# A change to a kernel

A Trainium2 kernel in raw Bass for eight cores. Each change is traced through the code before it is run; then its result is given, and at the end why.

## The inputs

From the reference program:

~~~python
D_MODEL = 1024
BATCH = 16
SEQ = 256
DEPTH = 1
DEC_BATCH = 2
DEC_SEQ = 1024
PAST_LEN = 512
GRID_W = 64
ML_HEADS = 4
ML_HEAD_DIM = D_MODEL // ML_HEADS
ML_WIDTH = ML_HEADS * ML_HEAD_DIM
DA_HEADS = 8
DA_HEAD_DIM = D_MODEL // (2 * DA_HEADS)
DA_V_DIM = 2 * DA_HEAD_DIM
DA_QK_WIDTH = 2 * DA_HEADS * DA_HEAD_DIM
DA_WIDTH = DA_HEADS * DA_V_DIM
D_FF = 2816
N_MOD = 9
N_GATE_COLS = 4 * ML_HEADS
CHUNK = 128
Q_BLOCK = 128
ROPE_BASE = 10000.0
EPS = 1e-6
IN_SIZES = (ML_WIDTH, ML_WIDTH, ML_WIDTH, ML_WIDTH, N_GATE_COLS,
            DA_QK_WIDTH, DA_QK_WIDTH, DA_WIDTH, D_MODEL, D_MODEL)
D_IN = 4 * ML_WIDTH + N_GATE_COLS + 2 * DA_QK_WIDTH + DA_WIDTH + 2 * D_MODEL
def setup_inputs(seed: int = 0) -> dict:
    key = jax.random.key(seed)
    ks = iter(jax.random.split(key, 48))
    nrm = lambda shape, s: jax.random.normal(next(ks), shape, jnp.float32) * s
    D, F = D_MODEL, D_FF
    i_b = nrm((DEPTH, 2, 1, ML_HEADS), 0.1)
    f_b = jnp.linspace(3.0, 6.0, ML_HEADS) + nrm((DEPTH, 2, 1, ML_HEADS), 0.1)
    return {
        'x_prompt': nrm((BATCH, SEQ, D), 1.0),
        'x_sample': nrm((DEC_BATCH, DEC_SEQ, D), 1.0),
        'c': nrm((DEC_BATCH, D), 1.0),
        'cache_k': nrm((DEC_BATCH, DEPTH, PAST_LEN, DA_HEADS, 2, DA_HEAD_DIM), 1.0),
        'cache_v': nrm((DEC_BATCH, DEPTH, PAST_LEN, DA_HEADS, DA_V_DIM), 1.0),
        'state_C': nrm((DEC_BATCH, DEPTH, 2, ML_HEADS, ML_HEAD_DIM, ML_HEAD_DIM), 0.05),
        'state_n': nrm((DEC_BATCH, DEPTH, 2, ML_HEADS, ML_HEAD_DIM), 0.1),
        'state_m': nrm((DEC_BATCH, DEPTH, 2, ML_HEADS), 1.0),
        'c_ctx': nrm((D,), 1.0),
        'w_ada': nrm((DEPTH, D, N_MOD * D), 0.5 * D ** -0.5),
        'b_ada': nrm((DEPTH, N_MOD * D), 0.02),
        'g_norm': 1.0 + nrm((DEPTH, 3, D), 0.05),
        'ffn1_w1': nrm((DEPTH, D, F), D ** -0.5),
        'ffn1_w3': nrm((DEPTH, D, F), D ** -0.5),
        'ffn1_w2': nrm((DEPTH, F, D), F ** -0.5),
        'ffn2_w1': nrm((DEPTH, D, F), D ** -0.5),
        'ffn2_w3': nrm((DEPTH, D, F), D ** -0.5),
        'ffn2_w2': nrm((DEPTH, F, D), F ** -0.5),
        'w_in': nrm((DEPTH, D, D_IN), D ** -0.5),
        'b_gate': jnp.concatenate([i_b, f_b], axis=2).reshape(DEPTH, N_GATE_COLS),
        'g_qn': 1.0 + nrm((DEPTH, DA_HEAD_DIM), 0.05),
        'g_kn': 1.0 + nrm((DEPTH, DA_HEAD_DIM), 0.05),
        'lam_q1': nrm((DEPTH, DA_HEAD_DIM), 0.1),
        'lam_k1': nrm((DEPTH, DA_HEAD_DIM), 0.1),
        'lam_q2': nrm((DEPTH, DA_HEAD_DIM), 0.1),
        'lam_k2': nrm((DEPTH, DA_HEAD_DIM), 0.1),
        'g_sub': 1.0 + nrm((DEPTH, DA_V_DIM), 0.05),
        'g_mh': 1.0 + nrm((DEPTH, ML_HEADS, ML_HEAD_DIM), 0.05),
        'w_br_m': nrm((DEPTH, ML_WIDTH, D), ML_WIDTH ** -0.5),
        'w_br_d': nrm((DEPTH, DA_WIDTH, D), DA_WIDTH ** -0.5),
        'w_out': nrm((DEPTH, D, D), D ** -0.5),
    }
~~~

## The kernel

This version passes the check below. Parts that the changes do not touch are left out, as marked.

~~~python
import math
from contextlib import ExitStack
import numpy as np
import concourse.bass as bass
import concourse.mybir as mybir
from concourse.bass_utils import run_bass_kernel_spmd
F32 = mybir.dt.float32
BF16 = mybir.dt.bfloat16
AF = mybir.ActivationFunctionType
ALU = mybir.AluOpType
AX = mybir.AxisListType
D = 1024
KC = 8
# ... lines 14 to 39 left out
def declare(nc):
    I, O = {}, {}
# ... lines 42 to 52 left out
    ):
        I[name] = nc.dram_tensor(name, list(shape), F32, kind="ExternalInput").ap()
# ... lines 55 to 57 left out
    ):
        O[name] = nc.dram_tensor(name, list(shape), F32, kind="ExternalOutput").ap()
    return I, O
def allocate(nc, st):
    T = NS()
    def sb(name, shape, dt=F32, stack=st):
        return stack.enter_context(nc.sbuf_tensor(name, list(shape), dt))
    T.ps = [st.enter_context(nc.psum_tensor("ps%d" % i, [128, 512], F32)) for i in range(6)]
    T.pst = [st.enter_context(nc.psum_tensor("pst%d" % i, [128, 1024], BF16)) for i in range(2)]
    for nm in ("idf", "onesf"):
        T.__setattr__(nm, sb(nm, [128, 128]))
    T.idb = sb("idb", [128, 128], BF16)
    T.onesb = sb("onesb", [128, 128], BF16)
    T.mneg = [sb("mneg%d" % d, [128, 128], BF16) for d in range(2)]
    T.eps = sb("epst", [128, 1])
    T.ring = [sb("wring%d" % i, [128, 4096], BF16) for i in range(4)]
    T.stage = [sb("stage%d" % i, [128, D]) for i in range(2)]
    T.sqb = [sb("nm_sqb%d" % i, [128, 1024], BF16) for i in range(4)]
    T.rstd = [sb("nm_rstd%d" % i, [128, 512]) for i in range(2)]
    T.hh = sb("hh", [128, 3, KC, 512], BF16)
    T.x0 = sb("x0", [128, KC, 512])
    T.x1 = sb("x1", [128, KC, 256])
    T.silu_c = sb("silu_c", [128, 16], BF16)
    T.craw = sb("craw", [128, 16])
    T.bada = sb("bada", [128, 72])
    T.gnorm = sb("gnorm", [128, 24])
    T.mods = sb("mods", [128, 72, 2])
    T.modA = sb("modA", [128, 3, KC, 2])
    T.modB = sb("modB", [128, 3, KC, 2])
    T.modG = sb("modG", [128, 3, KC, 2])
    T.perm = sb("a_perm", [128, 128], BF16)
    T.blk = sb("a_blk", [128, 128], BF16)
    T.arena = sb("arena", [128, 106176 // 4])
    def at(off, shape, dt=F32, parts=128):
        n = math.prod(shape)
        w = n if dt == F32 else n // 2
        v = T.arena[0:parts, off // 4:off // 4 + w]
        if dt != F32:
            v = v.bitcast(dt)
        if len(shape) == 1:
            return v
        names = " ".join("abc"[:len(shape)])
        return v.rearrange("p (%s) -> p %s" % (names, names), **dict(zip("abc", shape)))
# ... lines 101 to 109 stand in the diff
    T.mh = [NS(), NS()]
    for B, qk, tk in zip(T.mh, (24576, 43008), (30720, 64000)):
# ... lines 112 to 116 left out
    T.nu = [at(49152 + 512 * i, [256], BF16, 64) for i in range(3)]
    T.colo = at(50688, [7, 64])
    T.colx = at(52480, [7, 64])
    T.Cb = [at(54272 + 1032 * d, [2, 258], BF16) for d in range(2)]
    T.ibc = [at(56336 + 512 * d, [256], BF16) for d in range(2)]
    T.qi = [at(57360 + 1024 * d, [2, 256], BF16) for d in range(2)]
    T.C0 = [at(59408 + 2048 * d, [2, 256]) for d in range(2)]
    T.gmh = at(63504, [8])
    T.n0 = at(63536, [16])
    T.gb = at(63600, [2], F32, 64)
    T.m0s = at(63608, [1], F32, 64)
    T.g1 = at(63616, [12], F32, 64)
    T.nn = at(63664, [32])
    T.r4 = at(63792, [3, 8])
    T.ss = at(63888, [2, 8])
    T.wg = at(64000, [6, KC, 64], BF16)
    T.gmu = at(70144, [1 + 2 * 768], F32, 64)
    T.FX = [at(76296 + 5120 * i, [512 + 768], F32, 64) for i in range(3)]
    T.FO = [at(91656 + 1536 * i, [128 + 256], F32, 64) for i in range(3)]
    T.CO = [at(96264 + 2048 * i, [128 + 256 + 128], F32, 64) for i in range(3)]
    T.WX, T.WO = T.FX[1], T.FX[2]
    T.Dm = [at(76288 + 4608 * i, [6, 384], BF16) for i in range(2)]
    T.kw = [at(85504 + 2048 * u, [2, 2, 256], BF16) for u in range(2)]
    T.sT = [at(89600 + 1536 * u, [2, 384], BF16) for u in range(3)]
    T.h = at(94208, [3, 512])
    T.hn = at(100352, [3, 512], BF16)
    T.junk = at(103424, [256], BF16)
    T.tf = T.rstd
    T.Co = [T.stage[i // 2][:, (i % 2) * 512:(i % 2 + 1) * 512] for i in range(4)]
    T.kcol = [at(104416 + 64 * i, [16]) for i in range(2)]
    T.lamt = at(104544, [4, 64])
    T.lsc = at(105568, [4])
    T.gat = at(105584, [3])
    T.lnq = at(105596, [1])
    T.ra = at(105600, [3, 8])
    T.ss2 = at(105696, [2, 8])
    T.sq = {"q0": T.sqb[0][:, 0:512], "k0": T.sqb[0][:, 512:1024], "k1": T.sqb[1][:, 0:512], "k2": T.sqb[1][:, 512:1024],
            "q1": T.sqb[2][:, 0:256]}
    T.xg = {"q1": T.sqb[2][:, 256:512], "k1": T.sqb[3][:, 0:512], "k2": T.sqb[3][:, 512:1024]}
    T.vst = [at(30816 + 2048 * i, [2, 256]) for i in range(2)]
    T.xraw = [at(34912 + 2048 * i, [512]) for i in range(2)]
    T.v2 = [at(off, [12, 2, 130], BF16) for off in (24576, 43008)]
    T.qT = [at(off, [NOWN], BF16) for off in (39008, 40544)]
    T.kT = [at(off, [1536], BF16) for off in (94688, 82144)]
    T.attT = at(12288, [KC, NOWN], BF16)
    T.Es = at(49248, [2, 12, 256], BF16)
    T.Ep = [at(61536 + 2048 * u, [2, 2, 256], BF16) for u in range(2)]
    T.ckT = at(65632, [8, 512], BF16)
    T.cv = at(73824, [4, 8, 130], BF16)
    T.kn = [at(85216 + 2048 * i, [512]) for i in range(2)]
    T.o = at(89312, [3, 256])
    T.t = [at(92384 + 1024 * i, [256]) for i in range(2)]
    T.ob = at(97760, [3, 256], BF16)
    T.rs = {"q0": at(99296, [512]), "k0": at(101344, [512]), "q1": at(103392, [256])}
    T.cos, T.sin = T.stage
    T.ta, T.tb = T.rstd
    T.mgw = [at(off, [4096], BF16) for off in (24576, 32768, 61440, 69632)]
    T.wow = [at(off, [4096], BF16) for off in (77824, 86016)]
    T.t2 = at(40960, [512])
    T.yT = at(43008, [KC, NOWN], BF16)
    T.sg = [at(55296 + 2048 * i, [512]) for i in range(2)]
    T.t1 = at(59392, [512])
    T.w2f = at(61120, [4 * NFF * 256], BF16)
    return T
def semaphores(nc, st):
    S = NS()
    for nm in (
        "pconst", "vconst",
        "ad_in", "ad_si", "ada", "mod", "ad_mm", "ad_ev", "ad_tr", "ad_md",
        "nsq", "nss", "nrt", "nrx", "hh",
        "h1", "h3", "sil", "mul", "o", "res",
        "g_in", "g_wg", "g_pad", "g_nb", "gp", "g_ex", "g_ax", "g_wx", "g_lo", "g_ao", "g_wo", "g_nu", "g_tx", "g_to", "g_cx", "g_co",
        "g_st",
        "pj", "pa", "pv",
        "x", "xa", "xv", "dn", "s", "sd",
        "qi",
        "av", "rr", "tf", "nb", "hr", "hn",
        "a_in", "a_rp", "a_ck", "a_one", "a_lam", "a_lame", "sqa", "sqp", "sa", "sr", "rs", "qk", "kb", "vb", "sc", "ex", "ao", "od", "ar", "ob",
        "g4", "sgm", "y", "wo", "x2",
        "yst",
# ... lines 197 to 200 left out
    S.xld = many("xld", 3)
    S.aw = many("awl", 2)
    S.wr = many("wr", 4)
    S.w2 = many("w2d", 4)
    S.mgw = many("mgw", 4)
    S.wow = many("wow", 2)
    S.nvs = many("nvs", 2)
    S.nks = many("nks", 2)
    S.cl = many("cl", 2)
    S.aw0 = many("aw0", 4)
    S.cst = many("cst", 4)
# ... lines 212 to 267 left out
def core_tokens(h):
    D = lambda u: [("D", u, h, 0), ("D", u, h, 1)]
    ST = lambda u: [("ST", u, h, 0), ("ST", u, h, 1)]
    return ([("PF", h, 0)] + D(0) + [("S", 0, h), ("KT", 0, h), ("PF", h, 1)] + D(1) + [("S", 1, h), ("AV", 0, h), ("KT", 1, h)]
            + ST(0) + [("SQ", 0, h)] + D(2) + [("IB", h, 0), ("IB", h, 1), ("S", 2, h), ("AV", 1, h)] + ST(1)
            + [("SQ", 1, h), ("AV", 2, h)])
def weave(core, fills):
# ... lines 275 to 278 left out
            k += 1
        out.append(t)
# ... lines 281 to 287 stand in the diff
    out = [q[0], kk[0], q[1], ("MS", h, "q0"), kk[1], ("MS", h, "k0"), kk[2], ("MS", h, "q1"), ("KC", h), v[0], ("PM", h, "q1"), v[1],
           ("PM", h, "k1"), v[2], ("PM", h, "k2")]
    return [t for t in out if t]
# ... lines 291 to 298 left out
def mixer_order():
    F = lambda us: [("F",) + u for u in us]
    o = [("F", "o", c, g) for c in range(8) for g in range(2)]
    out = o[:8] + [("GPX",), ("GPO",)] + o[8:] + F(of_head(0, "qkv")) + F(of_head(1, "qk")) + [("GTX",), ("GTO",)] + F(of_head(0, "x"))
    q0, k0, _ = attn_fills(0)
    first = [("F", "av", 0, i) for i in range(6)] + q0 + k0
    rest = [F(of_head(1, "vx")), F(of_head(2, "qkvx")), F(of_head(3, "qkvx")), first]
    for h in range(4):
        core = core_tokens(h)
        if h:
# ... lines 309 to 315 stand in the diff
ORDER = mixer_order()
FILLS = [t[1:] for t in ORDER if t[0] == "F"]
XTOK = [t for t in ORDER if t[0] in ("D", "IB", "KT", "PF", "ST", "TR", "MS", "PM", "KC", "TA")]
DTOK = [t for t in ORDER if t[0] in ("PF", "ST", "AV")]
STOK = [t for t in ORDER if t[0] == "S"]
ATOK = [t for t in ORDER if t[0] == "AV"]
STTOK = [t for t in ORDER if t[0] == "ST"]
SCTOK = [t for t in ORDER if t[0] == "SC"]
AOTOK = [t for t in ORDER if t[0] == "AO"]
MSTOK = [t for t in ORDER if t[0] == "MS"]
SQTOK = [[t for t in FILLS if t[0] in ("aq", "ak") and (t[2] == 0) == p] for p in (False, True)]
QKTOK = [t for t in ORDER if t[0] == "PM" or t[0] == "MS" and t[2] != "q1"]
PVTOK = [t for t in FILLS if t[0] == "av" and t[2] < 2]
# ... lines 329 to 332 left out
def qk_count(h, kind):
    return QKTOK.index(("PM" if kind in ("q1", "k1", "k2") else "MS", h, kind)) + 1
def fill_engine(u):
    if u[0] == "av":
# ... lines 337 to 343 left out
    if u[0] == "v":
        return "A"
    return "A" if u[2] % 2 else "V"
def x_engine(t):
    return "A" if t[0] in ("D", "IB", "ST", "MS", "KC") else "V"
def counted(tokens, engine):
    n, out = {"A": 0, "V": 0}, {}
    for t in tokens:
        e = engine(t)
        n[e] += 1
        out[t] = (e, n[e])
    return out
FILL_AT = counted(FILLS, fill_engine)
X_AT = counted(XTOK, x_engine)
def unit_tokens(u):
    if u[0] == "ak":
        return 512 * u[2], 512
# ... lines 361 to 380 left out
        self.I, self.O = declare(nc)
        self.T = allocate(nc, st)
        self.S = semaphores(nc, st)
# ... lines 384 to 386 left out
def sp_program(k):
    nc, T, S, I, O = k.nc, k.T, k.S, k.I, k.O
    Y = nc.sync
    Y.dma_start(out=T.craw[:], in_=I["cv"]).then_inc(S.ad_in, 16)
    Y.dma_start(out=T.bada[:], in_=I["b_ada"]).then_inc(S.ad_in, 16)
    Y.dma_start(out=T.gnorm[:], in_=I["g_norm"]).then_inc(S.ad_in, 16)
    c0 = 0
    for g in range(3):
# ... lines 395 to 413 stand in the diff
            Y.dma_start(out=O["nm"][:, d, :], in_=T.g1[32 * d:32 * d + 8, 5:6]).then_inc(S.g_st, 16)
    for t in ORDER:
        if t[0] == "PF" and t[1] < 3:
            h, d = t[1], t[2]
            Y.wait_ge(S.xv, X_AT[t][1])
            Y.dma_start(out=T.C0[d][:], in_=I["sC"][d, h + 1].rearrange("(dc p) v -> p dc v", p=128)).then_inc(S.cl[d], 16)
        elif t[0] == "ST":
            u, h, d = t[1:]
            i = STTOK.index(t)
            e, n = X_AT[t]
            Y.wait_ge(S.xa, n)
            Y.dma_start(out=O["nC"][u, d, h].rearrange("(dc p) v -> p dc v", p=128), in_=T.Co[i % 4].rearrange("p (c v) -> p c v", c=2)).then_inc(S.cst[i % 4], 16)
            if t == STTOK[-1]:
                Y.wait_ge(S.dn, DTOK.index(t) + 1)
                Y.dma_start(out=O["nnT"], in_=T.nn[:]).then_inc(S.g_st, 16)
                for j in range(4):
                    Y.wait_ge(S.cst[j], 64)
                Y.dma_start(out=T.cos[:], in_=I["rope"][0]).then_inc(S.a_rp, 16)
                Y.dma_start(out=T.sin[:], in_=I["rope"][1]).then_inc(S.a_rp, 16)
        elif t[0] == "F" and t[1] == "av" and t[3] < 2:
            p, u = t[2], t[3]
            Y.wait_ge(S.pv, FILL_AT[t[1:]][1])
            Y.dma_start(out=O["nv"][u * 256:(u + 1) * 256, p * 256:(p + 1) * 256].rearrange("(t p) c -> p t c", p=128),
                        in_=T.vst[u]).then_inc(S.nvs[u], 16)
        elif t[0] == "MS" and t[2] == "k0":
            h = t[1]
            Y.wait_ge(S.qk, qk_count(h, "k0"))
            Y.dma_start(out=O["nkT"][h], in_=T.kn[h % 2]).then_inc(S.nks[h % 2], 16)
    for oc in range(KC):
        Y.wait_ge(S.res, 48 + 2 * oc + 2)
        Y.dma_start(out=O["yT"][oc, :, 0:512], in_=T.x0[:, oc, :]).then_inc(S.yst, 16)
        Y.dma_start(out=O["yT"][oc, :, 512:768], in_=T.x1[:, oc, :]).then_inc(S.yst, 16)
    Y.wait_ge(S.yst, 16 * 16)
    for i in range(4):
        Y.wait_ge(S.cst[i], 64)
    Y.wait_ge(S.g_st, 48)
    for i in range(2):
        Y.wait_ge(S.nvs[i], 64)
        Y.wait_ge(S.nks[i], 64)
def pool_ffn_gate_load(k, run, w1, w3, cg):
    G, T, S = k.nc.gpsimd, k.T, k.S
# ... lines 455 to 458 left out
        G.dma_start(out=T.ring[slot][:, 0:KC * nc], in_=src[:, c0:c0 + KC * nc]).then_inc(S.wr[slot], 16)
def pool_ada_load(k, b):
    G, T, S = k.nc.gpsimd, k.T, k.S
    if b >= 6:
        G.wait_ge(S.ad_mm, b - 5)
    G.dma_start(out=T.aw[b % 2][:].rearrange("p k n -> p (k n)"), in_=k.I["w_ada"][b]).then_inc(S.aw[b % 2], 16)
def pool_ffn1_loads(k):
    G, T, S, I = k.nc.gpsimd, k.T, k.S, k.I
    ada = 4
    for cg in range(6):
# ... lines 469 to 474 left out
        if cg == 1 or cg == 4:
            for q in range(4):
                if cg == 4:
                    G.wait_ge(S.o, 6 * (q + 1))
                G.dma_start(out=T.w2[:, q * 2816:(q + 1) * 2816], in_=I["f1w2"][cg // 4, q]).then_inc(S.w2[q], 16)
# ... lines 480 to 482 left out
def pool_ffn2_loads(k):
    G, T, S, I = k.nc.gpsimd, k.T, k.S, k.I
    for cg in range(6):
# ... lines 486 to 490 left out
        if cg == 1:
            G.wait_ge(S.x2, 16)
            for q in range(4):
                G.dma_start(out=T.w2f[:, q * 5632:(q + 1) * 5632], in_=I["f2w2"][q]).then_inc(S.w2[q], 16)
def pool_ml_load(k, b):
    G, T, S = k.nc.gpsimd, k.T, k.S
# ... lines 497 to 501 left out
    G.dma_start(out=T.ring[slot][:], in_=k.I["w_ml"][b]).then_inc(S.wr[slot], 16)
def last_fill(b):
    return max(i for i, u in enumerate(FILLS) if block_of(u) == b)
def pool_mixer(k):
    nc, T, S, I = k.nc, k.T, k.S, k.I
    G = nc.gpsimd
    loads = {FILLS[last_fill(b - 4)]: b for b in range(4, 14)}
    for t in ORDER:
        kind = t[0]
        if kind == "F" and t[1:] == ("av", 0, 0):
            G.wait_ge(S.av, ATOK.index(("AV", 2, 2)) + 1)
            G.memset(T.v2[0][:, :, :, 128:130], 1.0).then_inc(S.a_one, 1)
        if kind == "TR" and t[1:] == (3, 1):
            G.wait_ge(S.xv, X_AT[t][1])
            G.wait_ge(S.av, 12)
# ... lines 517 to 519 left out
            G.dma_start(out=T.ckT.rearrange("p a b -> p (a b)"), in_=I["ckT"]).then_inc(S.a_ck, 16)
            G.dma_start(out=T.cv[:, :, :, 0:128].rearrange("p a b c -> p (a b) c"), in_=I["cvv"].rearrange("p (a c) -> p a c", c=128)).then_inc(S.a_ck, 16)
# ... lines 522 to 527 left out
        if kind == "F" and t[1] in ("aq", "ak") and t[3] == 0:
            part, h = t[1][1] + "0", t[2]
            G.wait_ge(S.pv, FILL_AT[t[1:]][1])
            if h:
                G.wait_ge(S.x, XTOK.index(("MS", h - 1, part)) + 1)
            x = T.xraw[part == "k0"]
            G.tensor_tensor(T.sq[part], x, x, ALU.mult).then_inc(S.sqp, 1)
        if kind == "MS" and t[2] == "k0":
            h = t[1]
            G.wait_ge(S.qk, qk_count(h, "k0"))
# ... lines 538 to 542 left out
def pool_program(k):
    nc, T, S, I = k.nc, k.T, k.S, k.I
    G, ch = nc.gpsimd, k.vp
# ... lines 546 to 551 left out
    G.affine_select(T.mneg[0][:], T.mneg[0][:], [[1, 128]], ALU.is_ge, NEG, base=0, channel_multiplier=-1).then_inc(S.pconst, 1)
    G.affine_select(T.mneg[1][:], T.mneg[1][:], [[-1, 128]], ALU.is_ge, NEG, base=0, channel_multiplier=1).then_inc(S.pconst, 1)
    for b in range(4):
# ... lines 555 to 566 stand in the diff
        G.memset(t[:, 0:128], 0.0)
    for t in T.CO:
        G.memset(t[:, 0:128], -3.0e38)
        inst = G.memset(t[:, 384:512], -3.0e38)
    inst.then_inc(S.g_pad, 1)
    pool_mixer(k)
    for j in range(4):
        slot, _ = RING[("mg", j)]
        G.wait_ge(S.pj, 1 + last_fill(10 + j))
        G.dma_start(out=T.ring[slot][:], in_=I["w_mg"][j]).then_inc(S.wr[slot], 16)
# ... lines 577 to 579 left out
    for j in range(4):
# ... lines 581 to 583 left out
        G.dma_start(out=T.mgw[j], in_=I["w_mg"][4 + j]).then_inc(S.mgw[j], 16)
    G.wait_ge(S.ob, 8)
    for og in range(2):
        G.dma_start(out=T.wow[og], in_=I["w_mg"][8 + og]).then_inc(S.wow[og], 16)
    pool_ffn2_loads(k)
def pe_norm(k, j, n):
    nc, T, S = k.nc, k.T, k.S
    E = nc.tensor
    ps = T.pst[j % 2][:].bitcast(F32)
    if j >= 2:
        E.wait_ge(S.nrt, j - 1)
    if j == 3:
        E.wait_ge(S.ad_md, 14)
# ... lines 597 to 602 left out
    T, S, E = k.T, k.S, k.nc.tensor
# ... lines 604 to 628 left out
    T, S, E = k.T, k.S, k.nc.tensor
    scv = T.silu_c[:].rearrange("p (w kc) -> p kc w", w=2)
    ps = T.pst[0][:].bitcast(F32)
# ... lines 632 to 638 left out
    T, S, E = k.T, k.S, k.nc.tensor
    ps = T.pst[1][:].bitcast(F32)
# ... lines 641 to 647 left out
    T, S, E = k.T, k.S, k.nc.tensor
# ... lines 649 to 694 left out
def pe_ffn2(k):
    T, S, E = k.T, k.S, k.nc.tensor
    g3 = T.gT.rearrange("p (f n) -> p f n", f=NFF)
    for i, (fc, g) in enumerate(F2SEQ):
# ... lines 699 to 702 left out
        if i in (0, 3):
            E.wait_ge(S.hh, 7 + i // 3)
        if i < 3:
            E.wait_ge(S.x2, 12 + 2 * i)
# ... lines 707 to 719 left out
    for n in range(16):
# ... lines 721 to 730 left out
        for fc in range(NFF):
            if n < 2 and fc == NFF - 1:
                E.wait_ge(S.mul, 66 + 42 + g + 1)
# ... lines 734 to 739 stand in the diff
    if i >= 2:
        e, n = X_AT[XTOK[i - 2]]
        E.wait_ge(S.xa if e == "A" else S.xv, n)
# ... lines 743 to 746 left out
def pe_fill(k, u):
# ... lines 748 to 753 left out
    else:
        E.wait_ge(S.res, 48)
        E.wait_ge(S.hh, 4 + n)
# ... lines 757 to 779 left out
def pe_gates_others(k):
    T, S, E = k.T, k.S, k.nc.tensor
    E.wait_ge(S.hh, 6)
    E.wait_ge(S.g_wg, 16)
# ... lines 784 to 802 left out
def pe_rows_out(k, out, r, t0, n, stop):
    T, E = k.T, k.nc.tensor
    for i in range(3):
        inst = E.matmul(out, T.idb[0:64, r:r + 1].to_broadcast([64, 128]), T.nu[i][:, t0:t0 + n], start=(i == 0), stop=stop and i == 2)
# ... lines 807 to 813 stand in the diff
        if kind == "F":
            pe_fill(k, t[1:])
# ... lines 816 to 837 left out
        elif kind == "S":
# ... lines 839 to 843 left out
            if i >= 1:
                E.wait_ge(S.sd, i)
# ... lines 846 to 863 left out
            inst.then_inc(S.x, 1)
        elif kind == "ST":
# ... lines 866 to 872 stand in the diff
                for st in range(2):
                    w = T.kw[u][:, d, st, dc * 128:(dc + 1) * 128]
                    E.matmul(ps[:, dc * 256:(dc + 1) * 256], w, B.vo[:, 2 * u + st, :], start=(st == 0), stop=(st == 1))
                    inst = E.matmul(den[:, dc:dc + 1], w, one, start=(st == 0), stop=(st == 1))
            inst.then_inc(S.x, 1)
        elif kind == "PF":
# ... lines 879 to 885 stand in the diff
            for dc in range(2):
                for f in range(6):
                    w = B.kx[:, d, f, dc * 128:(dc + 1) * 128]
                    E.matmul(ps[:, dc * 256:(dc + 1) * 256], w, B.vx[:, f, :], start=(f == 0), stop=(f == 5))
                    inst = E.matmul(den[:, dc:dc + 1], w, one, start=(f == 0), stop=(f == 5))
            inst.then_inc(S.x, 1)
        elif kind == "AV":
# ... lines 893 to 899 stand in the diff
                E.wait_ge(S.tf, i)
                E.wait_ge(S.nb, i)
            if u == 2:
                E.wait_ge(S.xv, X_AT[("PF", h, 1)][1])
                E.wait_ge(S.qi, 2 * h + 2)
            for d in range(2):
                for tt in (d, 1 - d):
# ... lines 907 to 909 left out
                    if u == 2:
                        parts += [(T.qi[d][:, dc, tt * 128:(tt + 1) * 128], T.Cb[d][:, dc, 0:256], T.Cb[d][:, dc, 256:257]) for dc in range(2)]
# ... lines 912 to 914 left out
            inst.then_inc(S.av, 1)
# ... lines 916 to 924 left out
        elif kind == "MS":
# ... lines 926 to 928 left out
            E.wait_ge(S.a_ck, 32)
            E.wait_ge(S.sqa if part == "q1" else S.sqp, sq_count(h, part))
            E.matmul(ps[:, 0:n], T.blk[:], T.sq[part], start=True, stop=True).then_inc(S.x, 1)
        elif kind == "PM":
# ... lines 933 to 935 left out
            E.wait_ge(S.a_ck, 32)
            E.wait_ge(S.pa, xg_count(h, part))
            E.matmul(ps[:, 0:n], T.perm[:], T.xg[part], start=True, stop=True).then_inc(S.x, 1)
        elif kind == "KC":
            h = t[1]
            ps = x_bank(k, t).bitcast(F32)
            E.wait_ge(S.sqa, sq_count(h, "k2"))
            for kt in range(8):
                inst = E.matmul(ps[:, 2 * kt:2 * kt + 2], T.sq["k1" if kt < 4 else "k2"][:, (kt % 4) * 128:(kt % 4 + 1) * 128],
                                T.blk[:, 0:128:64], start=True, stop=True)
            inst.then_inc(S.x, 1)
        elif kind == "SC":
            h, i = t[1:]
            n = SCTOK.index(t)
            if n == 0:
                E.wait_ge(S.sd, len(STOK))
                E.wait_ge(S.dn, len(DTOK))
            if i == 0:
                E.wait_ge(S.qk, qk_count(h, "q0"))
                E.wait_ge(S.kb, h + 1)
            elif i == 2 or i == 4:
                E.wait_ge(S.qk, qk_count(h, "k1" if i == 2 else "k2"))
            if n == 6:
                E.wait_ge(S.a_ck, 64)
# ... lines 960 to 974 left out
        elif kind == "AO":
# ... lines 976 to 981 left out
            else:
                E.wait_ge(S.tf, len(ATOK))
                E.wait_ge(S.nb, len(ATOK))
                E.wait_ge(S.a_one, 3)
            E.wait_ge(S.pv, max(FILL_AT[f][1] for f in FILLS if f[0] == "av" and f[1] == p))
            if u < 2:
                E.wait_ge(S.vb, PVTOK.index(("av", p, u)) + 1)
# ... lines 989 to 1008 left out
def pe_merge_bank(k, p):
# ... lines 1010 to 1018 left out
    elif last[0] == "w":
        E.wait_ge(S.x2, 8 * last[1] + last[2] + 1)
# ... lines 1021 to 1153 left out
def act_attn_unit(k, u, ps):
# ... lines 1155 to 1157 left out
    A.wait_ge(S.a_in, 32)
    if h:
        A.wait_ge(S.qk, qk_count(h - 1, part))
        A.wait_ge(S.x, XTOK.index(("MS", h - 1, "q1") if part == "q1" else ("KC", h - 1)) + 1)
    A.activation(out=T.sq[part], in_=ps[:, 0:n], func=AF.Square).then_inc(S.sqa, 1)
    A.activation(out=T.xg[part], in_=ps[:, 0:n], func=AF.Copy, scale=T.gat[:, 0:1] if part == "q1" else T.gat[:, 1:2]).then_inc(S.pa, 1)
# ... lines 1164 to 1168 left out
def act_mixer(k):
    T, S, A = k.T, k.S, k.nc.scalar
    for t in ORDER:
# ... lines 1172 to 1175 left out
        elif kind == "GPX":
            A.wait_ge(S.nrx, 6)
            A.wait_ge(S.g_pad, 1)
# ... lines 1179 to 1187 left out
        elif kind == "GTX":
# ... lines 1189 to 1192 left out
            A.copy(T.colx[:].rearrange("p i r -> p (i r)"), T.pst[1][:].bitcast(F32)[:, 0:448]).then_inc(S.g_cx, 1)
        elif kind == "GTO":
            A.wait_ge(S.g_ao, 1)
            A.copy(T.WO[:, 0:256], T.CO[0][:, 128:384]).then_inc(S.g_wo, 1)
# ... lines 1197 to 1199 left out
            A.copy(T.WO[:, 768:896], T.g1[:, 3:4].to_broadcast([64, 128])).then_inc(S.g_wo, 1)
            A.wait_ge(S.g_to, 1)
            A.copy(T.colo[:].rearrange("p i r -> p (i r)"), T.pst[0][:].bitcast(F32)[:, 0:448]).then_inc(S.g_co, 1)
            A.wait_ge(S.g_co, 1)
            A.wait_ge(S.g_cx, 1)
        elif kind == "D":
# ... lines 1206 to 1208 left out
            A.wait_ge(S.x, XTOK.index(t) + 1)
            if h >= 2:
                A.wait_ge(S.sd, STOK.index(("S", u, h - 2)) + 1)
            A.activation(out=T.Dm[h % 2][:, 2 * u + d, 0:256], in_=ps[:, 0:256], func=AF.Exp, bias=T.colo[:, d, r:r + 1])
            A.activation(out=T.Dm[h % 2][:, 2 * u + d, 256:384], in_=ps[:, 256:384], func=AF.Exp, bias=T.colo[:, 1 - d, r:r + 1]).then_inc(S.xa, 1)
        elif kind == "IB":
            h, d = t[1:]
            ps = T.pst[XTOK.index(t) % 2][:].bitcast(F32)
            r = row(2, h, d)
            A.wait_ge(S.x, XTOK.index(t) + 1)
            if h:
                A.wait_ge(S.qi, 2 * (h - 1) + d + 1)
            A.activation(out=T.ibc[d][:], in_=ps[:, 0:256], func=AF.Exp, bias=T.colo[:, 6, r:r + 1]).then_inc(S.xa, 1)
        elif kind == "ST":
            i = STTOK.index(t)
            A.wait_ge(S.x, XTOK.index(t) + 1)
            if i >= 4:
                A.wait_ge(S.cst[i % 4], 16 * (i // 4))
            A.copy(T.Co[i % 4], T.pst[XTOK.index(t) % 2][:].bitcast(F32)).then_inc(S.xa, 1)
        elif kind == "AV":
            u, h = t[1:]
            i = ATOK.index(t)
# ... lines 1231 to 1235 left out
        elif kind == "SQ":
            u, h = t[1:]
            A.wait_ge(S.nb, ATOK.index(("AV", u, h)) + 1)
# ... lines 1239 to 1249 left out
        elif kind == "MS":
            h, part = t[1:]
            n = T.sq[part].shape[-1]
            A.wait_ge(S.x, XTOK.index(t) + 1)
            if h:
                A.wait_ge(S.qk, qk_count(h - 1, part))
            A.activation(out=T.rs[part], in_=T.pst[XTOK.index(t) % 2][:].bitcast(F32)[:, 0:n], func=AF.Ln, scale=1.0 / 64.0,
                         bias=T.eps[:, 0:1]).then_inc(S.xa, 1)
            A.wait_ge(S.xa, X_AT[t][1])
# ... lines 1259 to 1262 left out
        elif kind == "KC":
            h = t[1]
            A.wait_ge(S.x, XTOK.index(t) + 1)
            A.activation(out=T.kcol[h % 2], in_=T.pst[XTOK.index(t) % 2][:].bitcast(F32)[:, 0:16], func=AF.Ln, scale=1.0 / 64.0,
                         bias=T.eps[:, 0:1]).then_inc(S.xa, 1)
            A.wait_ge(S.xa, X_AT[t][1])
            k.va.inc(A.activation(out=T.kcol[h % 2], in_=T.kcol[h % 2], func=AF.Exp, scale=-0.5))
            k.va.wait()
        elif kind == "SC":
# ... lines 1272 to 1275 left out
            if SCTOK.index(t) == 0:
                A.wait_ge(S.xv, X_AT[("TR", 3, 1)][1])
# ... lines 1278 to 1495 left out
def dve_fill(k, u):
# ... lines 1497 to 1500 left out
    if u[0] == "av":
# ... lines 1502 to 1505 left out
        if i < 2:
            if p:
                V.wait_ge(S.nvs[i], 16 * p)
                V.wait_ge(S.vb, PVTOK.index(("av", p - 1, i)) + 1)
# ... lines 1510 to 1514 left out
    if u[0] in ("aq", "ak"):
# ... lines 1516 to 1519 left out
        V.tensor_copy(T.xraw[part == "k0"], ps[:]).then_inc(S.pv, 1)
        return
    if u[1] >= 2:
        V.wait_ge(S.av, ATOK.index(("AV", 2, u[1] - 2)) + 1)
# ... lines 1524 to 1531 left out
            V.tensor_scalar(B.kx[:, d, f, :], ps[:, 0:256], T.colx[:, f, row(2, h, d):row(2, h, d) + 1], None, ALU.mult)
        inst = V.tensor_copy(B.vx[:, f, :], ps[:, 256:512])
# ... lines 1534 to 1540 stand in the diff
    V.wait_ge(S.a_in, 32)
    ch.inc(V.memset(T.lnq, math.log(0.125)))
    for i in range(2):
        ch.inc(V.tensor_tensor(T.lamt[:, 2 * i], T.lamt[:, 2 * i], T.lamt[:, 2 * i + 1], ALU.mult))
    ch.inc(V.tensor_scalar(T.gat[:, 2:3], T.gat[:, 2:3], 1.0 - LAM_INIT, None, ALU.mult))
    ch.wait()
    V.tensor_reduce(T.lsc[:, 0:2], T.lamt[:, 0:4:2, :], AX.X, ALU.add).then_inc(S.a_lam, 1)
    for t in ORDER:
        kind = t[0]
        if kind == "F":
# ... lines 1551 to 1564 left out
        elif kind == "S":
# ... lines 1566 to 1568 left out
            V.wait_ge(S.xa, X_AT[("D", u, h, 1)][1])
            if h:
                V.wait_ge(S.av, ATOK.index(("AV", u, h - 1)) + 1)
# ... lines 1572 to 1576 left out
            inst.then_inc(S.sd, 1)
        elif kind == "KT":
            u, h = t[1:]
            ps = T.pst[XTOK.index(t) % 2][:]
            V.wait_ge(S.x, XTOK.index(t) + 1)
            if h:
                V.wait_ge(S.x, XTOK.index(("ST", u, h - 1, 1)) + 1)
            for d in range(2):
                r = row(u, h, d)
                for st in range(2):
                    inst = V.tensor_scalar(T.kw[u][:, d, st, :], ps[:, st * 256:(st + 1) * 256], T.colo[:, 4 + st, r:r + 1], None, ALU.mult)
            inst.then_inc(S.xv, 1)
        elif kind == "ST":
# ... lines 1590 to 1596 stand in the diff
            V.wait_ge(S.cl[d], 16 * (h + 1))
            if h:
                V.wait_ge(S.av, ATOK.index(("AV", 2, h - 1)) + 1)
# ... lines 1600 to 1606 stand in the diff
                                   op0=ALU.mult, op1=ALU.add).then_inc(S.xv, 1)
        elif kind == "IB":
            h, d = t[1:]
            e, n = X_AT[t]
            V.wait_ge(S.xa, n)
            if h:
                V.wait_ge(S.av, ATOK.index(("AV", 2, h - 1)) + 1)
# ... lines 1614 to 1616 left out
        elif kind == "AV":
            u, h = t[1:]
            i = ATOK.index(t)
            V.wait_ge(S.av, i + 1)
# ... lines 1621 to 1627 stand in the diff
            V.wait_ge(S.dn, DTOK.index(t) + 1)
            V.reciprocal(T.r4[:, u, 4:8], T.r4[:, u, 0:4]).then_inc(S.rr, 1)
            V.wait_ge(S.rr, i + 1)
            V.wait_ge(S.tf, i + 1)
            if h:
                V.wait_ge(S.hn, h)
# ... lines 1634 to 1638 left out
        elif kind == "HN":
            h = t[1]
            V.wait_ge(S.hr, h + 1)
            if h:
                V.wait_ge(S.x, XTOK.index(("TR", h - 1, 1)) + 1)
# ... lines 1644 to 1647 left out
        elif kind == "TR":
            h, dc = t[1:]
            V.wait_ge(S.x, XTOK.index(t) + 1)
            V.wait_ge(S.pa, max(FILL_AT[f][1] for f in FILLS if f[0] == "o"))
            c = 2 * h + dc
            V.scalar_tensor_tensor(out=T.hmT[:, c, :], in0=T.pst[XTOK.index(t) % 2][:, 0:768], scalar=T.gmh[:, c:c + 1],
                                   in1=T.sgoT[:, c, :], op0=ALU.mult, op1=ALU.mult).then_inc(S.xv, 1)
# ... lines 1655 to 1672 left out
        elif kind == "PM":
# ... lines 1674 to 1676 left out
            V.wait_ge(S.x, XTOK.index(t) + 1)
            V.wait_ge(S.a_rp, 32)
            V.wait_ge(S.qk, QKTOK.index(t))
            V.tensor_tensor(T.tb[:, 0:n], T.pst[XTOK.index(t) % 2][:].bitcast(F32)[:, 0:n], T.sin[:, c0:c0 + n], ALU.mult).then_inc(S.xv, 1)
            V.wait_ge(S.pa, xg_count(h, part))
            ch.inc(V.tensor_tensor(T.ta[:, 0:n], T.xg[part], T.cos[:, c0:c0 + n], ALU.mult))
            V.wait_ge(S.xv, X_AT[t][1])
# ... lines 1684 to 1686 left out
            if part == "q1":
                ch.inc(V.tensor_tensor(T.ta[:, 0:n], T.ta[:, 0:n], T.tb[:, 0:n], ALU.add))
                ch.wait()
                V.wait_ge(S.rs, MSTOK.index(("MS", h, "q1")) + 1)
                V.tensor_tensor(T.qT[h % 2][:, 512:768], T.ta[:, 0:n], T.rs["q1"], ALU.mult).then_inc(S.qk, 1)
# ... lines 1692 to 1818 left out
def attention_constants():
    perm = np.zeros((128, 128), np.float32)
# ... lines 1821 to 1824 left out
    blk = np.kron(np.eye(2, dtype=np.float32), np.ones((64, 64), np.float32))
# ... lines 1826 to 1832 left out
def mixer_weights(w, b):
# ... lines 1834 to 1840 left out
    wg = np.zeros((128, 3, 2, KC, 64), np.float32)
# ... lines 1842 to 1857 left out
def make_in_maps(inp):
    f = lambda a: np.ascontiguousarray(np.asarray(a, dtype=np.float32))
    xp, xs = f(inp["x_prompt"]), f(inp["x_sample"])
    shared = dict(
# ... lines 1862 to 1869 left out
        g_att=np.ascontiguousarray(np.stack([np.tile(f(inp["g_qn"][0]), 2), np.tile(f(inp["g_kn"][0]), 2), f(inp["g_sub"][0])], axis=1)),
        aconst=attention_constants(),
        lamv=f(np.stack([inp["lam_q1"][0], inp["lam_k1"][0], inp["lam_q2"][0], inp["lam_k2"][0]])),
# ... lines 1873 to 1903 left out
def kernel(**inputs):
# ... lines 1905 to 1915 left out
    nn = np.zeros((16, 1, 2, 4, 256), np.float32)
# ... lines 1917 to 1929 left out
~~~

## The check

Each version is built for the chip and then run in the instruction-level simulator with its race detector on. The run must end, and the outputs must be finite and agree with the reference within bounds. A version can fail by a data race, a semaphore race, a deadlock, NaN or inf, wrong values, a read of memory that it has not written, or a refusal by the build. The simulator fills memory that was never written with NaN and refuses most reads of bytes that still belong to an earlier tile. The race detector takes semaphore waits and drains, with what follows from them, as order. Queue order serves between TensorE's matmuls and transposes, except in the row-tile case below; on another engine it does not order a compute instruction's write after an earlier compute instruction's read, whatever the distance. It also counts as data races, when nothing orders them, two engines on one PSUM bank and 32-partition quadrant, reads included; two matmuls from different row tiles of one tiling mode into one bank and quadrant; and two Pool instructions in which different Q7 cores both read or both write the same 16 partitions, the cores being counted from each operand's start partition. A wait on an engine's compute instruction covers its earlier compute instructions. Most reads of SBUF or PSUM bytes last written under another tensor's name are refused, padding included.

## Change 1, to the kernel above

~~~diff
--- before.py
+++ after.py
@@ -101,9 +101,9 @@
     T.gT = at(0, [NFF * 768], BF16)
     T.sil = [at(33792 + 2048 * i, [512]) for i in range(2)]
     T.w2 = at(37888, [NFF * 512], BF16)
-    T.x1b = at(60416, [KC, 256])
-    T.x2 = at(68608, [KC, 512])
-    T.aw = [at(84992 + 8192 * i, [KC, 512], BF16) for i in range(2)]
+    T.aw = [at(60416 + 8192 * i, [KC, 512], BF16) for i in range(2)]
+    T.x1b = at(76800, [KC, 256])
+    T.x2 = at(84992, [KC, 512])
     T.arow = [t[0:2, 0:512] for t in T.stage]
     T.hmT = at(0, [KC, NOWN], BF16)
     T.sgoT = at(12288, [KC, NOWN], BF16)
@@ -281,7 +281,7 @@
     return out + fills[k:]
 def attn_fills(h):
     return ([("F", "aq", h, g) for g in range(2)], [("F", "ak", h, g) for g in range(3)],
-            [("F", "av", (h + 1) // 2, i) for i in ((0, 1, 2) if h % 2 else (3, 4, 5)) if h < 7 and h > 0])
+            [("F", "av", (h + 1) // 2, i) for i in {1: (3, 4), 2: (5,), 0: (), 7: ()}.get(h, (0, 1, 2) if h % 2 else (3, 4, 5))])
 def attn_stream(h):
     q, kk, v = attn_fills(h)
     v = v + [None] * 3
@@ -309,7 +309,9 @@
             core = core[:3] + [("HN", h - 1)] + core[3:6] + [("TR", h - 1, 0)] + core[6:8] + [("TR", h - 1, 1)] + core[8:]
         out += weave(core, rest[h])
         out.append(("SQ", 2, h))
-    out += [("HN", 3), ("TR", 3, 0), ("TR", 3, 1)] + [t for t in attn_stream(0) if t[0] != "F"]
+    v = [("F", "av", 1, i) for i in range(3)]
+    out += [("HN", 3), v[0], v[1], ("TR", 3, 0), ("TR", 3, 1), ("MS", 0, "q0"), ("MS", 0, "k0"), v[2], ("MS", 0, "q1"), ("KC", 0),
+            ("PM", 0, "q1"), ("PM", 0, "k1"), ("PM", 0, "k2")]
     for h in range(8):
         out += weave(attn_core(h), attn_stream(h + 1) if h < 7 else [])
     return out + [("SA", 2, 7), ("HA", 7), ("TA", 7)]
@@ -395,19 +397,18 @@
         for x, o, n in xpieces(T, g, False):
             Y.dma_start(out=x[:].rearrange("p k n -> p (k n)"), in_=I["xT"][:, c0:c0 + KC * n]).then_inc(S.xld[g], 16)
             c0 += KC * n
-    Y.wait_ge(S.hh, 6)
-    Y.wait_ge(S.ad_md, 14)
-    Y.wait_ge(S.g_pad, 1)
+    Y.dma_start(out=T.gat, in_=I["g_att"]).then_inc(S.a_in, 16)
+    Y.dma_start(out=T.lamt.rearrange("p a b -> p (a b)"), in_=I["lamv"].rearrange("a b -> (a b)").partition_broadcast(128)).then_inc(S.a_in, 16)
+    Y.wait_ge(S.ad_mm, 14)
     Y.dma_start(out=T.gb[:], in_=I["b_gate"]).then_inc(S.g_in, 16)
     with nc.allow_non_contiguous_dma(reason="tiny state_m load"):
         Y.dma_start(out=T.m0s[:], in_=I["sm"]).then_inc(S.g_in, 16)
     Y.dma_start(out=T.gmu[:], in_=I["mu"]).then_inc(S.g_in, 16)
     Y.dma_start(out=T.gmh[:], in_=I["g_mh"]).then_inc(S.g_in, 16)
     Y.dma_start(out=T.n0[:], in_=I["sn"]).then_inc(S.g_in, 16)
+    Y.wait_ge(S.o, 48)
     for d in range(2):
         Y.dma_start(out=T.C0[d][:], in_=I["sC"][d, 0].rearrange("(dc p) v -> p dc v", p=128)).then_inc(S.cl[d], 16)
-    Y.dma_start(out=T.gat, in_=I["g_att"]).then_inc(S.a_in, 16)
-    Y.dma_start(out=T.lamt.rearrange("p a b -> p (a b)"), in_=I["lamv"].rearrange("a b -> (a b)").partition_broadcast(128)).then_inc(S.a_in, 16)
     Y.wait_ge(S.g_ao, 1)
     with nc.allow_non_contiguous_dma(reason="tiny state_m store"):
         for d in range(2):
@@ -555,12 +556,14 @@
         G.dma_start(out=T.gT[:, b * 4096:(b + 1) * 4096], in_=I["w_ada"][b]).then_inc(S.aw0[b], 16)
     pool_ffn1_loads(k)
     for b in range(4):
+        if b == 2:
+            G.wait_ge(S.ad_mm, 14)
+            G.dma_start(out=T.wg.rearrange("p a b c -> p (a b c)"), in_=I["w_gate"]).then_inc(S.g_wg, 16)
         pool_ml_load(k, b)
+    G.dma_start(out=T.perm[:], in_=I["aconst"][:, 0:128]).then_inc(S.a_ck, 16)
+    G.dma_start(out=T.blk[:], in_=I["aconst"][:, 128:256]).then_inc(S.a_ck, 16)
     G.wait_ge(S.hh, 6)
     G.wait_ge(S.ad_md, 14)
-    G.dma_start(out=T.perm[:], in_=I["aconst"][:, 0:128]).then_inc(S.a_ck, 16)
-    G.dma_start(out=T.blk[:], in_=I["aconst"][:, 128:256]).then_inc(S.a_ck, 16)
-    G.dma_start(out=T.wg.rearrange("p a b c -> p (a b c)"), in_=I["w_gate"]).then_inc(S.g_wg, 16)
     for t in T.FX:
         G.memset(t[:, 0:512], 0.0)
     for t in T.FO:
@@ -734,6 +737,14 @@
             inst = E.matmul(T.ps[n % 6][:, 0:w], wv[:, fc, (oc % 2) * 128:(oc % 2 + 1) * 128],
                             g3[:, fc, g * 512:g * 512 + w], start=(fc == 0), stop=(fc == NFF - 1))
         inst.then_inc(S.o, 1)
+def den_at(k, t):
+    i = DTOK.index(t)
+    return k.T.ps[5][:, 8 * (i % 4):8 * (i % 4) + 8]
+def pe_den(k, t):
+    i = DTOK.index(t)
+    if i >= 4:
+        k.nc.tensor.wait_ge(k.S.dn, i - 3)
+    return den_at(k, t)
 def x_bank(k, t):
     T, S, E = k.T, k.S, k.nc.tensor
     i = XTOK.index(t)
@@ -807,7 +818,6 @@
     return inst
 def pe_mixer(k):
     T, S, E = k.T, k.S, k.nc.tensor
-    den = T.ps[5]
     one = T.onesb[:, 0:1]
     for t in ORDER:
         kind = t[0]
@@ -866,7 +876,7 @@
             u, h, d = t[1:]
             ps = x_bank(k, t).bitcast(F32)
             B = T.mh[h % 2]
-            E.wait_ge(S.dn, DTOK.index(t))
+            den = pe_den(k, t)
             E.wait_ge(S.xv, X_AT[("KT", u, h)][1])
             E.wait_ge(S.pa, max(FILL_AT[f][1] for f in of_head(h, "v")))
             for dc in range(2):
@@ -879,7 +889,7 @@
             h, d = t[1:]
             ps = x_bank(k, t).bitcast(F32)
             B = T.mh[h % 2]
-            E.wait_ge(S.dn, DTOK.index(t))
+            den = pe_den(k, t)
             if d == 0:
                 for eng, sem in (("A", S.pa), ("V", S.pv)):
                     E.wait_ge(sem, max(FILL_AT[f][1] for f in of_head(h, "x") if FILL_AT[f][0] == eng))
@@ -893,7 +903,7 @@
             u, h = t[1:]
             i = ATOK.index(t)
             B = T.mh[h % 2]
-            E.wait_ge(S.dn, DTOK.index(t))
+            den = pe_den(k, t)
             E.wait_ge(S.sd, STOK.index(("S", u, h)) + 1)
             E.wait_ge(S.pa, max(FILL_AT[f][1] for f in of_head(h, "v")))
             if i:
@@ -1534,7 +1544,6 @@
     inst.then_inc(S.pv, 1)
 def dve_mixer(k):
     T, S, V, ch = k.T, k.S, k.nc.vector, k.vv
-    den = T.ps[5]
     V.wait_ge(S.g_in, 80)
     V.wait_ge(S.g_pad, 1)
     V.tensor_scalar(T.g1[:, 0:1], T.gb[:, 1:2], -1.0, None, ALU.mult).then_inc(S.g_nb, 1)
@@ -1590,7 +1599,7 @@
             u, h, d = t[1:]
             V.wait_ge(S.x, XTOK.index(t) + 1)
             c = ((u * 2 + d) * 4 + h) * 2
-            V.tensor_copy(T.nn[:, c:c + 2], den[:, 0:2]).then_inc(S.dn, 1)
+            V.tensor_copy(T.nn[:, c:c + 2], den_at(k, t)[:, 0:2]).then_inc(S.dn, 1)
         elif kind == "PF":
             h, d = t[1:]
             V.wait_ge(S.x, XTOK.index(t) + 1)
@@ -1600,7 +1609,7 @@
             r = row(2, h, d)
             dec = T.colx[:, 6, r:r + 1]
             c = (d * 4 + h) * 2
-            V.scalar_tensor_tensor(out=T.Cb[d][:, :, 256], in0=T.n0[:, c:c + 2], scalar=dec, in1=den[:, 0:2],
+            V.scalar_tensor_tensor(out=T.Cb[d][:, :, 256], in0=T.n0[:, c:c + 2], scalar=dec, in1=den_at(k, t)[:, 0:2],
                                    op0=ALU.mult, op1=ALU.add).then_inc(S.dn, 1)
             V.scalar_tensor_tensor(out=T.Cb[d][:, :, 0:256], in0=T.C0[d][:], scalar=dec,
                                    in1=T.pst[XTOK.index(t) % 2][:].bitcast(F32).rearrange("p (c v) -> p c v", c=2),
@@ -1621,7 +1630,7 @@
             em = T.colo[:, 2:4, :].rearrange("p t (d r) -> p d t r", d=2)[:, :, :, 4 * u + h]
             r4 = T.r4[:, u, 4:8].rearrange("p (d t) -> p d t", d=2)
             t4 = T.r4[:, u, 0:4].rearrange("p (d t) -> p d t", d=2)
-            dv = den[:, 0:4].rearrange("p (d t) -> p d t", d=2)
+            dv = den_at(k, t)[:, 0:4].rearrange("p (d t) -> p d t", d=2)
             ch.inc(V.tensor_tensor(t4, dv, em, ALU.max))
             ch.wait()
             V.scalar_tensor_tensor(out=t4, in0=dv, scalar=-1.0, in1=t4, op0=ALU.mult, op1=ALU.max).then_inc(S.dn, 1)
~~~

### Trace

1. Hunks in order.
 - Arena: `aw` to 60416, `x1b` to 76800, `x2` to 84992.
 - `attn_fills`: the av pieces are split differently over heads 1 and 2. `mixer_order`: `av 1, 0..2` move to the tail of the mLSTM part, with the MS/KC/PM tokens listed by hand.
 - `sp_program`: `gat` and `lamt` load early; gate inputs wait on `S.ad_mm` 14; `C0` waits on `S.o` 48.
 - `pool_program`: `wg`, `perm` and `blk` load earlier.
 - New `den_at`/`pe_den`: the denominators rotate over four 8-column slots of `T.ps[5]`; ST, PF and AV on PE wait `dn >= i-3` instead of `dn >= i`.
 - DVE reads of `den` in ST, PF and AV go through `den_at`.

2. Arena sums. `aw`: 60416 + 2*8192 = 76800. `x1b`: 8*256*4 = 8192, so 76800 to 84992. `x2`: 8*512*4 = 16384, so 84992 to 101376. `w2` is 37888 + 22*512*2 = 60416 if NFF is 2816/128 = 22. Nothing overlaps among these, and 101376 is below the arena's 106176.

3. Can the early `gat`/`lamt` loads be overwritten? `lamt` is at 104544 to 105568 and `gat` at 105584 to 105596, both above `x2`'s end of 101376. `T.junk` ends at 103936 and `kcol` at 104544. Of the views with printed offsets, `rs["q1"]` (103392 to 104416) also stops short. Closed by those offsets.

4. Do the earlier gate loads hit live `aw` bytes? `gb` 63600, `m0s` 63608, `gmh` 63504, `n0` 63536, `wg` 64000 to 70144, and `gmu` 70144 to 76292 lie within `aw` 60416 to 76800. `Y.wait_ge(S.ad_mm, 14)` and `G.wait_ge(S.ad_mm, 14)` stand before them. Blocks 0 to 3 go to `T.gT`; with `if b >= 6: G.wait_ge(S.ad_mm, b - 5)`, block 6 reuses block 4's slot after count 1, so `ad_mm` counts the `aw` blocks. If there are 18 blocks (9*1024/512), that gives 14 of them, and the wait covers the last read. `C0` at 59408 to 63504 crosses `w2`'s tail (to 60416); it waits `S.o` 48. FFN1's 48 output groups fit the `res` 48 offset used later. The loop that increments is left out.

5. FX, FO and CO memsets now fall on `x1b` and `x2`: FX[0] starts at 76296 and CO[2] ends at 96264 + 4096 + 2048 = 102408. They keep `G.wait_ge(S.hh, 6)` and `G.wait_ge(S.ad_md, 14)` ahead of them. FX already overlapped the old `x2` at 68608 to 84992 under that same wait. FX[0]'s first 504 bytes now fall on `aw`, whose final use is covered by the earlier Pool wait on `ad_mm` 14. The norm instructions that read `x2` are omitted, so no fault is taken here.

6. Fill order. h=1 gives `av 1` pieces 3, 4 and h=2 gives piece 5, with 0 to 2 in the tail; group 1 still has 0..5 exactly once. For h=3 the group is 2, pieces 0 to 2, and for h=4 group 2, pieces 3 to 5. All are before their AO use if the heads pair up as before. The tables are derived from `ORDER`, so counts follow.

7. Denominator slots. Per head `DTOK` is PF0, PF1, AV0, ST00, ST01, AV1, ST10, ST11, AV2: for head 0 indices 0 to 8. Slots: i=3 uses columns 24 to 31, i=4 columns 0 to 7. Reuse: i=4 waits `dn >= 1`, which is PF0's read of columns 0 to 7, so the same columns are safe. AV for h > 0 continues in the same order. Column reuse closes with `wait_ge(k.S.dn, i - 3)`.

8. Different columns, though, still lie in one bank: `k.T.ps[5][:, 8 * (i % 4):...]` is one 2 KiB bank, all 128 partitions. The Trainium skill's PSUM page says that TensorE writing and VectorE reading the same bank and quadrant collide even at disjoint columns. Does something else order the read of i=3 against the write of i=4?

9. PE at ST01 (head 0, u=0, d=1, i=4): `pe_den` waits `dn >= 1`. Head 0's `XTOK` is PF0 0, D 1-2, KT0 3, PF1 4, D 5-6, KT1 7, ST00 8, ST01 9. `x_bank` waits on `XTOK[i - 2]`, here KT1, a DVE count in `xv`. The remaining waits are `xv` for KT0 and `pa` for the head's v fills. DVE's ST00 read, `V.tensor_copy(T.nn[:, c:c + 2], den_at(k, t)[:, 0:2]).then_inc(S.dn, 1)`, comes after KT1 on the DVE queue, so the KT1 wait does not cover it. It starts once `S.x` reaches ST00's count, which is when PE begins ST01. PE writes `den[:, dc:dc + 1]` in bank 5 on all four quadrants while DVE reads bank 5. The removed `dn >= 4` had covered this pair.

10. Could a fill woven between close it? `weave` may insert an F token, and the bank waits in `pe_fill` are left out. A fill would have to wait on a DVE result later than ST00's copy. A second pair tests this: ST11 is `XTOK` 15 and waits `XTOK` 13, `IB`, an ACT count; i=7 needs only `dn >= 4`. Reads of i=5 (AV1) and i=6 (ST10) stay open by the printed waits. The pattern repeats over four heads; at a boundary AV waits `tf` and `nb`, which cover nothing after the previous AV.

11. AV0 (i=2) against ST00 (i=3) is also open: ST00's `x_bank` waits on D(1,1), an ACT result issued before AV0, and its `dn` test is skipped since i < 4. AV0's DVE chain has two reads of `dv`. Many unordered pairs exist.

12. Forecast: the moved buffers and loads close as far as printed, while the relaxed `dn` wait leaves PE writes and DVE reads on `ps[5]` unordered. That is a PSUM bank conflict, reported as a data race. No earlier-met fault was found. The only escape is an unseen wait in every woven gap, which is unlikely.

Verdict before the run: it fails with a data race (chance of passing: 5 in 100).

### Result

The version failed with a data race.

~~~text
PsumBankConflict: PSUM bank conflict (core 0): DVE READ(ps5) and the earlier PE WRITE(ps5) both use PSUM bank 5, partitions 0-31, and nothing orders them: the earlier instruction is PE instruction #2554 and engine DVE is only synchronized with PE instructions through #2534.
Prior Instruction I-3368 :  PE Matmult out=[dt.float32@ps5_set+25:[[512, 128], [1, 1]]] in=[dt.bfloat16@onesb_set:[[128, 128], [1, 1]], dt.bfloat16@arena_set+43136:[[53088, 128], [1, 128]]] start_tensor_calc=False stop_tensor_calc=True tile_size=(128, 128) tile_position=(0, 0)  update:S[x]++1
Current Instruction I-11291 : DVE TensorTensor out=[dt.float32@arena_set+15948:[[26544, 128], [1, 4]]] in=[dt.float32@ps5_set+16:[[512, 128], [1, 4]], dt.float32@arena_set+12800:[[26544, 128], [32, 2], [64, 2]]] op=AluOpType.max  update:S[vch]++1
~~~

## Trying a fix

Step 11 found this pair: matmul I-3368 writes `ps5` column 25, slot 3 (ST, i=3), while DVE I-11291 reads columns 16 to 19, slot 2 (AV, i=2). One wait in `pe_den`, for `dn` at i, covers ST, PF and AV alike.

~~~diff
--- before.py
+++ after.py
@@ -743,6 +743,6 @@
 def pe_den(k, t):
     i = DTOK.index(t)
-    if i >= 4:
-        k.nc.tensor.wait_ge(k.S.dn, i - 3)
+    if i:
+        k.nc.tensor.wait_ge(k.S.dn, i)
     return den_at(k, t)
 def x_bank(k, t):
~~~

Before token i writes bank 5, PE now waits until DVE has finished the denominator reads of all i earlier tokens, as the passing kernel did; the slots, moved buffers and early loads stay. The token order within `DTOK` is unchanged, so no deadlock should follow. The risk is a second fault behind the first: `av 1` pieces 0 to 2 now write `v2[1]` and `vst` before the TR tokens, and their waits are partly left out. Chance of passing: 77 in 100.

The patched version passed the check.

The run confirms that ordering `ps[5]` is enough; the patched version was not run on a chip. The patch cures the fault and gives up the overlap `i - 3` was meant to allow, so the slots gain nothing. The forecast's "pieces 0 to 2 now write `v2[1]` and `vst` before the TR tokens" is false: `v[2]` follows the TR tokens, and `vst` serves pieces 0 and 1. That risk rested partly on left-out lines.

## Why change 1 failed

The rule is on the Trainium skill's PSUM page: two engines that access the same bank and quadrant at the same time collide even at disjoint columns, which raises an error and mostly gives wrong reads. Before the change, `E.wait_ge(S.dn, DTOK.index(t))` protected these lines, with a count of 3 for ST(0,0,0), which is AV(0,0)'s last read of `dv`. After it, `pe_den` waits for nothing at i=3, so ST(0,0,0)'s matmuls may write slot 3 while AV(0,0) still reads slot 2. A chip would be harmed where the two overlap in time (not run).

The trace in hindsight. The forecast was right. Steps 7 and 8 decided it: disjoint columns, one bank. Step 11 names the reported pair; step 9's ST00/ST01 pair is open by the same rule as far as the waits are printed, but was not the one reported.

Step 3's "Closed by those offsets" is false: `T.w2f` runs from 61120 to 61120 + 4*22*256*2 = 106176 and covers both `lamt` and `gat`. What keeps it off them is its late load, behind `G.wait_ge(S.x2, 16)`, not its offset. This had no part in the failure.

Steps 4, 5 and 10 rested on left-out lines. The failing run settles step 10's doubt for the reported gap only: no unseen wait orders AV0's read before ST00's write. The patched version keeps the arena move, the early loads and the reordered fills of steps 2 to 6 as the change made them, and it passed, so the check found no fault in them; no run tested any of them alone.

To carry over. When a change gives one PSUM bank rotating column slots and relaxes the reuse wait, check each TensorE write against every access of another engine to the other slots that may still be pending: a different column in the same bank and quadrant is not separate.
